# A change to a kernel

A Trainium2 kernel in raw Bass. Each change is traced through the code before it is run; then its result is given, and at the end why.

## The inputs

From the reference program:

~~~python
D_MODEL = 1024
BATCH = 1
SEQ = 2048
DEPTH = 1
CHUNK = 64
Q_BLOCK = 128
MLA_HEADS = 8
QK_NOPE_DIM = 64
QK_ROPE_DIM = 32
V_HEAD_DIM = 64
Q_LORA_RANK = 256
KV_LORA_RANK = 128
ROPE_THETA = 10000.0
ATTN_WIDTH = MLA_HEADS * V_HEAD_DIM
CONV_GROUPS = 8
CONV_DIM = D_MODEL // 2
CONV_WIDTH = 3
MIX_WIDTH = ATTN_WIDTH + CONV_DIM
IN_SIZES = (Q_LORA_RANK, KV_LORA_RANK, QK_ROPE_DIM, CONV_DIM, CONV_DIM, CONV_DIM)
IN_COLS = sum(IN_SIZES)
IN_OFFSETS = tuple(int(v) for v in np.cumsum(IN_SIZES)[:-1])
N_GROUPS = 4
EXPERTS_PER_GROUP = 8
N_EXPERTS = N_GROUPS * EXPERTS_PER_GROUP
TOP_K = 2
D_EXPERT = 256
DISPATCH_BLOCK = 128
N_MOD = 6
RMS_EPS = 1e-6
NEG_INF = -1e30
kernel_name = 'hymba_mla_shortconv_hmoe_adaln_block'
~~~

## The kernel

This version passes the check below. Parts that the changes do not touch are left out, as marked.

~~~python
import math
from contextlib import ExitStack
import numpy as np
import concourse.bass as bass
from concourse import mybir
P = 128
F32 = mybir.dt.float32
F32R = mybir.dt.float32r
BF16 = mybir.dt.bfloat16
I32 = mybir.dt.int32
ALU = mybir.AluOpType
ACT = mybir.ActivationFunctionType
AX = mybir.AxisListType
D = 1024
KD = D // P
S = 2048
NT = S // P
# ... lines 18 to 20 left out
HEADS = 8
# ... lines 22 to 24 left out
VD = 64
# ... lines 26 to 44 left out
C_ID, C_ONE, C_TRI, C_FOLD = 0, 128, 256, 384
# ... lines 46 to 83 left out
class Steps:
    def __init__(self, eng, sem):
        self.eng, self.sem, self.count, self.last = eng, sem, {}, None
        self.it, self.per, self.base = None, {}, {}
    def __call__(self, ins, sem=None):
        sem = sem or self.sem
        ins.then_inc(sem, 1)
        self.count[sem.name] = self.count.get(sem.name, 0) + 1
        self.last = sem
    def wait(self):
        if self.last is not None:
            n = self.count[self.last.name]
            self.eng.wait_ge(self.last, n if self.it is None else self.it * self.per[self.last.name] + n)
    def enter(self, it, per):
        self.it, self.per, self.base, self.last = it, {s.name: n for s, n in per.items()}, dict(self.count), None
    def leave(self, trips):
        self.wait()
        for k, n in self.count.items():
            made = n - self.base.get(k, 0)
            assert made == self.per.get(k, 0), (k, made)
            self.count[k] = n + made * (trips - 1)
        self.it, self.last = None, None
def hold(eng, sem, value, passed):
    eng.wait_ge(sem, value)
    eng.sem_inc(passed, 1)
# ... lines 109 to 126 left out
LATE_W = 4 * D // LATE
# ... lines 128 to 131 left out
def project(nc, T, st):
    with ExitStack() as ctx:
        sb = lambda name, shape, dt=F32: ctx.enter_context(nc.sbuf_tensor(name, shape, dt))
        sem = lambda name: st["done_sems"].append(ctx.enter_context(nc.semaphore(name))) or st["done_sems"][-1]
        cst, cols, modc, csil, g1row, g2row, fgrow, cs, qn, kvn, KR, mix_dram, mod_dram = (st[k] for k in (
# ... lines 137 to 156 left out
        bank = ctx.enter_context(nc.psum_tensor("pbank", [P, 8, 512], F32))
# ... lines 158 to 171 left out
        dve_step = sem("dve_step0")
# ... lines 173 to 178 left out
        def made(n, user):
# ... lines 180 to 193 left out
        def _(sp):
# ... lines 195 to 215 left out
            for dst, src in small:
                sp.dma_start(dst, src).then_inc(ld_small, 16)
# ... lines 218 to 232 left out
            sp.dma_start(wuq[:, :, 0:HEADS * QKD], q).then_inc(ld_up, 16)
            sp.dma_start(wuq[:, :, HEADS * QKD:], q[:, :, 0:QKD]).then_inc(ld_up, 16)
            for w, name, more in ((wuk, "w_uk", 1), (wuv, "w_uv", 2)):
                src = T[name].rearrange("l p n -> p (l n)")
                sp.dma_start(w[:, 0:HEADS * NOPE], src).then_inc(ld_up, 16)
                sp.dma_start(w[:, HEADS * NOPE:], src[:, 0:more * NOPE]).then_inc(ld_up, 16)
# ... lines 239 to 254 left out
        def _(po):
            def load_half(h, j):
                first, ks = 2 * D + h * LATE_W, slice(j * KD // 2, (j + 1) * KD // 2)
                po.dma_start(wmod[:, ks], w_ada[:, ks, first:first + LATE_W]).then_inc(ld_wmod[j], 16)
# ... lines 259 to 345 left out
        def _(ve):
# ... lines 347 to 351 left out
            def angles(n):
# ... lines 353 to 355 left out
                V.wait()
                V(ve.tensor_copy(posf, posi[:, at(n)]))
                V.wait()
                V(ve.tensor_scalar(posf, posf, cst[:, C_FREQ:C_FREQ + 1], None, ALU.mult))
                V.wait()
                V(ve.tensor_scalar(turn, posf, 1 / TWO_PI, cst[:, C_TURN:C_TURN + 1], ALU.mult, ALU.add))
                V.wait()
                V(ve.tensor_scalar(turn, turn, ROUND, ROUND, ALU.add, ALU.subtract))
                for part in (PI_1, PI_2, PI_3, PI_4):
                    V.wait()
                    V(ve.scalar_tensor_tensor(posf, turn, -part, posf, ALU.mult, ALU.add))
                V.wait()
                V(ve.tensor_scalar(posf, posf, cst[:, C_PHASE:C_PHASE + 1], PI_IN, ALU.add, ALU.min))
                V.wait()
                V(ve.tensor_scalar(posf, posf, -PI_IN, None, ALU.max), angle_ready)
            def signs(n):
                ve.wait_ge(sines_done, n + 1)
                V(ve.tensor_scalar(cs[:, at(n)], cs[:, at(n)], cst[:, C_SIGN:C_SIGN + 1], None, ALU.mult))
                V.wait()
                V(ve.memset(cs[0:64, at(n)], 1.0))
            def x_means(n):
                if n < NG:
                    ve.wait_ge(x_squared, GT * (n + 1))
                    V.wait()
                    V(ve.tensor_scalar(sr[:], ss[:], 1 / D, EPS, ALU.mult, ALU.add))
                    V.wait()
# ... lines 382 to 389 left out
            def inverse(n, user, j, width):
                ve.wait_ge(product_done, made(n, user))
                V.wait()
                V(ve.tensor_scalar(rq[:, j], half_of(n, user), 1 / width, EPS, ALU.mult, ALU.add), dve_read)
                V.wait()
                V(ve.reciprocal(rq[:, j], rq[:, j]), inverse_ready)
            def gate_in(n, g):
                ve.wait_ge(product_done, made(n, f"c{g}"))
                ve.wait_ge(*read_by(n, f"u{g}"))
                V.wait()
                V(ve.tensor_copy(z[:, 0:TAPS - 1], halo[:, g]))
                V(ve.tensor_tensor(z[:, TAPS - 1:], half_of(n, f"c{g}"), uc[:], ALU.mult), dve_read)
                V.wait()
# ... lines 403 to 405 left out
                for i in (1, 0):
                    V.wait()
                    V(ve.scalar_tensor_tensor(t3[:], z[:, i:i + 512], tap(i), t3[:], ALU.mult, ALU.add))
            def gate_out(n, g):
                ve.wait_ge(product_done, made(n, f"b{g}"))
                if n * NCH + g >= 2:
                    ve.wait_ge(conv_stored[g % 2], 16 * ((n * NCH + g) // 2))
                V.wait()
                V(ve.tensor_tensor(conv[:, g % 2], half_of(n, f"b{g}"), t3[:], ALU.mult), conv_done)
            def late_half(h, j):
# ... lines 416 to 419 left out
                for k in range(j * KD // 2, (j + 1) * KD // 2):
                    V.wait()
                    last = half_used if (k + 1) % (KD // 2) == 0 else None
# ... lines 423 to 430 left out
            for j in range(2):
                a, w = acc[:, j, 0:D], wada[j]
                ve.wait_ge(ld_wada[j], 16)
                V.wait()
                V(ve.tensor_scalar(a, w[:, 0:D], csil[:, 0:1], None, ALU.mult))
                for k in range(1, KD):
                    V.wait()
# ... lines 438 to 442 left out
            V.wait()
            V(ve.tensor_tensor(modc[:, 0:16], bank[:, 6, 0:16], cols[:, 0:16], ALU.add))
            V.wait()
# ... lines 446 to 452 left out
            for n in range(NG):
                for s in range(SLICES):
# ... lines 455 to 465 left out
                    if s == 3:
                        x_means(n + 1)
                        ve.wait_ge(product_done, made(n, "kr"))
                        if n:
                            ve.wait_ge(conv_stored[1], 16 * n * NCH // 2)
                        V.wait()
# ... lines 472 to 481 left out
                    if s == 6:
                        ve.wait_ge(product_done, made(n, "fold"))
# ... lines 484 to 491 left out
        def _(act):
            A = Steps(act, silu_done)
# ... lines 494 to 499 left out
            def squares(n, tiles):
                if n < NG:
# ... lines 502 to 504 left out
                    for q in tiles:
                        A.wait()
                        A(act.activation(xsq, xt[:, q], ACT.Square, accum_out=ss[:, q:q + 1]), x_squared)
            def root_x(n):
                if n < NG:
                    act.wait_ge(x_mean, n + 1)
                    A(act.activation(rx[:], sr[:], ACT.Sqrt), x_root)
                    if n:
                        A.wait()
                        for q in range(GT):
                            A(act.activation(xt[:, q], xt[:, q], ACT.Identity, scale=rx[:, q:q + 1]), x_scaled)
            def copy_in(n, k):
                if n < NG:
# ... lines 518 to 522 left out
                    if n >= 2 and k == 0:
                        act.wait_ge(product_done, made(n - 2, USERS[-1]))
                    A.wait()
                    A(act.activation(hhi[:, n % 2, k], hf[:, k % 2], ACT.Copy), hi_done)
            def evacuate(n, user, to, j):
                act.wait_ge(product_done, made(n, user))
                A(act.activation(to, half_of(n, user), ACT.Copy))
                if n and j == 0:
                    act.wait_ge(product_done, made(n - 1, "sumkv"))
# ... lines 532 to 536 left out
            def copy_u(n, g):
                act.wait_ge(product_done, made(n, f"u{g}"))
                act.wait_ge(product_done, made(n, "sumq"))
# ... lines 540 to 575 left out
GQ = 4
GROUPS = NT // GQ
STEP_OF = [(g, kt) for g in range(GROUPS) for kt in range(GQ * (g + 1))]
STEPS_HEAD = len(STEP_OF)
CHUNK_OF = [(i, n) for i in range(NT) for n in range(i // GQ + 1)]
assert len(CHUNK_OF) == STEPS_HEAD
AHEAD = 20
LEAD = 1
TILE_END = [CHUNK_OF.index((i, i // GQ)) for i in range(NT)]
SPREAD = [TILE_END[GQ * (g + 1) - 1] + 2 - AHEAD for g in range(GROUPS)]
SPREAD_AT = {m % STEPS_HEAD: (g, m < 0) for g, m in enumerate(SPREAD)}
MAXIMA_AHEAD = sum(c < AHEAD for c in TILE_END)
GROUPS_AHEAD = sum(m < 0 for m in SPREAD)
# ... lines 589 to 599 stand in the diff
        sb = lambda name, shape, dt=F32: ctx.enter_context(nc.sbuf_tensor(name, shape, dt))
        sem = lambda name: ctx.enter_context(nc.semaphore(name))
        cst, cols, cs, qn, kvn, KR, mix_dram = (st[k] for k in (
# ... lines 603 to 610 stand in the diff
        raw = sb("raw", [P, 2, 512])
        wuq, wuk, wuv = (st[k] for k in ("wuq", "wuk", "wuv"))
        wq, wk = sb("wq", [P, 2, KQ, P]), sb("wk", [P, 2, NOPE])
        cmax, nmax = sb("cmax", [P, 2, 4]), sb("nmax", [P, NT])
        bank = ctx.enter_context(nc.psum_tensor("tbank", [P, 8, 512], F32))
        scores, plain, outp, made, spread = bank[:, 0:2], bank[:, 2:4], bank[:, 4:6], bank[:, 6], bank[:, 7]
        rope_ready, rows_act, rope_rest, filled = (sem(n) for n in ("rope_ready", "rows_act", "rope_rest", "filled"))
# ... lines 618 to 626 stand in the diff
        dve_step, passed_pool = sem("dve_step2"), st["passed_pool"]
        block = ctx.enter_context(nc.Block())
        def key_cols(i, n):
            return min(512, (i + 1) * P - n * 512)
# ... lines 631 to 639 stand in the diff
            return sum(chunk_at(k)[0] in TILE_END for k in range(m))
        @block.sync
        def _(sp):
            for k in range(2):
# ... lines 644 to 651 stand in the diff
                for b in range(2):
                    for g in range(GROUPS):
                        sp.wait_ge(divided, hp * 2 * GROUPS + (b * GROUPS + g + 4))
                        sp.dma_start(mix_dram[VD * b:VD * (b + 1), bass.ds(hp, 1), g * 512:(g + 1) * 512],
                                     on[:, (g + 1) % 2:(g + 1) % 2 + 1]).then_inc(stored[(g + 1) % 2], 16)
            sp.wait_ge(stored[0], 16 * (HEADS * GROUPS // 2 + 1))
            sp.wait_ge(stored[1], 16 * HEADS * GROUPS // 2)
        @block.tensor
        def _(pe):
            def make(c, b):
                n = c // 2
                if c % 2 == 0:
                    ins = pe.matmul(made[0:NOPE], wk[:, b], kvn[:, n * 512:(n + 1) * 512], start=True, stop=True)
# ... lines 665 to 675 left out
            def plain_scores(chunk, b, seq):
                i, n = CHUNK_OF[chunk]
                w = key_cols(i, n)
                if not (isinstance(seq, int) and seq < 2):
                    pe.wait_ge(plain_read, seq - 1)
                pe.matmul(plain[:, chunk % 2, 0:w], Qhi[0:QKD, b, i * P:(i + 1) * P],
                          Khi[0:QKD, b, n * 512:n * 512 + w], start=True, stop=True).then_inc(plain_done, 1)
            def spread_maxima(g, head):
                pe.wait_ge(diag_ready, head * NT + GQ * (g + 1))
                if not (isinstance(head, int) and g == 0):
                    pe.wait_ge(neg_copied, head * GROUPS + g)
                pe.matmul(spread, onesr[:], diag[:, g % 2], start=True, stop=True).then_inc(spread_done, 1)
            pe.wait_ge(weights_ready, 1)
# ... lines 689 to 696 left out
            for v in range(V_EARLY):
                pe.wait_ge(made_dve, V_EARLY_AFTER[v])
                make_values(v, 0, bank[:, V_EARLY_BANK[v]])
            pe.wait_ge(made_dve, 6)
            pe.wait_ge(rope_ready, 1)
            for chunk in range(AHEAD):
                i, n = CHUNK_OF[chunk]
                if i % GQ == 0 and n == 0:
                    pe.wait_ge(qlo_done, i // GQ + 1)
                plain_scores(chunk, 0, chunk)
                if chunk - AHEAD in SPREAD:
                    pe.wait_ge(made_dve, 8)
                    spread_maxima(SPREAD.index(chunk - AHEAD), 0)
            def score(m, b, head):
                g, kt = STEP_OF[m]
                j = first_tile(g, kt)
                out = scores[:, m % 2, j * P:512]
                q = slice(g * 512 + j * P, (g + 1) * 512)
                k = slice(kt * P, (kt + 1) * P)
                if kt == 0:
                    pe.wait_ge(neg_copied, head * GROUPS + (g + 1))
                if not (isinstance(head, int) and m < 2):
                    pe.wait_ge(exp_done, head * STEPS_HEAD + (m - 1))
                every = QKD + 1 + (GQ if kt >= GQ * g else 0)
                pe.matmul(out, Khi[0:every, b, k], Qhi[0:every, b, q], start=True, stop=False)
                pe.matmul(out, Klo[0:QKD, b, k], Qhi[0:QKD, b, q], start=False, stop=False)
                pe.matmul(out, Khi[0:QKD, b, k], Qlo[0:QKD, b, q], start=False, stop=True
                          ).then_inc(scores_done, 1)
            pe.wait_ge(rows_act, 8)
# ... lines 726 to 755 stand in the diff
                        else:
                            score(m + LEAD - STEPS_HEAD, 1 - b, nxt)
                        chunk, ahead = chunk_at(m)
                        i, n = CHUNK_OF[chunk]
                        if i % GQ == 0 and n == 0:
                            pe.wait_ge(qlo_done, (nxt if ahead else head) * 4 + (i // GQ + 1))
# ... lines 762 to 773 stand in the diff
                                pe.wait_ge(made_dve, nxt * 8 + c)
                            make(c, 1 - b)
                        if (b, m) in V_AT:
# ... lines 777 to 789 stand in the diff
            def weights(b, head):
                h = ROPE // 2
                at = head * QKD
                W(ve.tensor_copy(wq[:, b, :, 0:QKD], wuq[:, :, bass.ds(at, QKD)]))
                W(ve.tensor_copy(wq[:, b, :, QKD:QKD + h], wuq[:, :, bass.ds(at + (NOPE + h), h)]))
                W(ve.tensor_copy(wq[:, b, :, QKD + h:P], wuq[:, :, bass.ds(at + NOPE, h)]))
                W(ve.tensor_copy(wk[:, b], wuk[:, bass.ds(head * NOPE, NOPE)]), weights_ready)
            def part(c, b, head):
                n = c // 2
                at = slice(n * 512, (n + 1) * 512)
                if c % 2 == 0:
                    ve.wait_ge(khi_done, head * 4 + (n + 1))
                    W(ve.tensor_tensor(Klo[0:NOPE, b, at], made[0:NOPE], Khi[0:NOPE, b, at].bitcast(F32),
                                       ALU.subtract), made_dve)
                else:
                    ve.wait_ge(made_done, head * 8 + (c + 1))
                    ve.wait_ge(qlo_done, head * 4 + max(n - 1, 0))
                    W.wait()
                    W(ve.tensor_tensor(qf[0:QKD, n % 2], made[0:QKD], cs[0:QKD, at], ALU.mult))
                    W(ve.tensor_tensor(turned_q[NOPE:QKD], made[QKD:P], cs[QKD:P, at], ALU.mult), made_dve)
                    W.wait()
                    W(ve.tensor_tensor(qf[NOPE:QKD, n % 2], qf[NOPE:QKD, n % 2], turned_q[NOPE:QKD], ALU.add),
                      qf_ready)
            def maximum(chunk, seq):
                i, n = CHUNK_OF[chunk]
                last = chunk == TILE_END[i]
                w = key_cols(i, n)
                ve.wait_ge(plain_done, seq + 1)
                if last:
                    W(ve.memset(plain[0:64, chunk % 2, w - 64:w], -BIG))
                    W.wait()
# ... lines 821 to 828 stand in the diff
                    W.wait()
                W(ve.reciprocal(rs[:, r * P:(r + 1) * P], raw[VD:P, g % 2, r * P:(r + 1) * P]))
                if r == 3:
                    p = (g + 1) % 2
                    ve.wait_ge(stored[p], (head * 2 + (g + 1) // 2) * 16)
                    W.wait()
                    W(ve.tensor_tensor(on[:, p], raw[0:VD, g % 2], rs[:], ALU.mult), divided)
            def rope_low(b):
                ve.wait_ge(rope_ready, b + 1)
                W(ve.tensor_tensor(Klo[NOPE:QKD, b], KR[NOPE:QKD], Khi[NOPE:QKD, b].bitcast(F32), ALU.subtract), rope_rest)
            weights(0, 0)
            W(ve.tensor_copy(onesr[:], cst[:, C_ONE:C_ONE + P]))
            rope_low(0)
            for n in range(4):
                at = slice(n * 512, (n + 1) * 512)
                ve.wait_ge(khi_done, n + 1)
                W(ve.tensor_tensor(Klo[0:NOPE, 0, at], bank[0:NOPE, n], Khi[0:NOPE, 0, at].bitcast(F32),
                                   ALU.subtract), made_dve)
            for n in range(4):
                at = slice(n * 512, (n + 1) * 512)
                ve.wait_ge(made_done, 4 + n + 1)
                ve.wait_ge(qlo_done, max(n - 1, 0))
                W.wait()
                W(ve.tensor_tensor(qf[0:QKD, n % 2], bank[0:QKD, 4 + n], cs[0:QKD, at], ALU.mult))
                W(ve.tensor_tensor(turned_q[NOPE:QKD], bank[QKD:P, 4 + n], cs[QKD:P, at], ALU.mult), made_dve)
# ... lines 854 to 859 stand in the diff
                        maximum(chunk, chunk)
            W(ve.memset(outp[:, 1], 1.0), out_set)
# ... lines 862 to 869 stand in the diff
                        maximum(chunk_at(m)[0], hp * 2 * STEPS_HEAD + (b * STEPS_HEAD + AHEAD + m))
                        if m == 0:
                            W.wait()
                            weights(1 - b, hp * 2 + (b + 1))
                        if PART_AT.get(m - KEYS_AFTER, 1) % 2 == 0:
# ... lines 875 to 880 stand in the diff
                    if b == 0:
                        W.wait()
                W.leave(HEADS // 2)
            for r in range(4):
                divide(r, GROUPS - 1, HEADS - 1)
        @block.scalar
        def _(act):
            A = Steps(act, exp_done)
            def part(c, b, head):
                n = c // 2
                at = slice(n * 512, (n + 1) * 512)
                if c % 2 == 0:
                    act.wait_ge(made_done, head * 8 + (c + 1))
                    A(act.activation(Khi[0:NOPE, b, at], made[0:NOPE], ACT.Copy), khi_done)
                else:
                    act.wait_ge(qf_ready, head * 4 + (n + 1))
# ... lines 897 to 903 stand in the diff
                A(act.activation(Qhi[QKD:QKD + 1, b, g * 512:(g + 1) * 512], spread[QKD:QKD + 1], ACT.Copy),
                  neg_copied)
            def copy_out(g, head):
                act.wait_ge(out_done, head * GROUPS + (g + 2))
                act.wait_ge(divided, head * GROUPS + (g + 2))
                A(act.activation(raw[:, g % 2], outp[:, g % 2], ACT.Copy), out_free)
            below = slice(QKD, QKD + 1 + GQ)
            def rope(b):
                A(act.activation(Khi[NOPE:QKD, b], KR[NOPE:QKD], ACT.Copy), rope_ready)
            def mask_rows(b, g):
                for k, parts in enumerate((Khi, Qhi)):
                    A(act.activation(parts[below, b, g * 512:(g + 1) * 512], qf[below, k], ACT.Copy), rows_act)
            rope(0)
            for n in range(4):
                at = slice(n * 512, (n + 1) * 512)
                act.wait_ge(made_done, n + 1)
                A(act.activation(Khi[0:NOPE, 0, at], bank[0:NOPE, n], ACT.Copy), khi_done)
            act.wait_ge(ld_rows, 32)
            for n in range(4):
                part(2 * n + 1, 0, 0)
# ... lines 924 to 943 stand in the diff
                        if PART_AT.get(m - QUERIES_SPLIT_AFTER, 0) % 2:
                            part(PART_AT[m - QUERIES_SPLIT_AFTER], 1 - b, hp * 2 + (b + 1))
                        if (b, m - 1) in V_AT:
                            copy_values(V_AT.index((b, m - 1)), hp + b)
                        if m - 1 in SPREAD_AT:
                            g, ahead = SPREAD_AT[m - 1]
                            copy_maxima(g, 1 - b if ahead else b, hp * 2 + (b + ahead))
            copy_out(GROUPS - 1, HEADS - 1)
        @block.gpsimd
        def _(po):
            def rest(n, b, head):
                at = slice(n * 512, (n + 1) * 512)
# ... lines 956 to 980 stand in the diff
    with ExitStack() as ctx:
        sb = lambda name, shape, dt=F32: ctx.enter_context(nc.sbuf_tensor(name, shape, dt))
        sem = lambda name: ctx.enter_context(nc.semaphore(name))
        cst, cols, modc, g1row, g2row, logits, mix_dram, mod_dram, x2_dram, xs_dram = (st[k] for k in (
            "cst", "cols", "modc", "g1row", "g2row", "logits", "mix_dram", "mod_dram", "x2_dram", "xs_dram"))
        macc = sb("macc_all", [P, LATE_HALVES, 512])
        NR = NGRP + NEXP
        wout = sb("wout", [P, 2 * NCH, D])
        whi, wlo = sb("whi", [P, 2 * NCH, D], F32R), sb("wlo", [P, 2 * NCH, D], F32R)
        mhi, mlo = sb("mhi", [P, 2, 2 * NCH, P], F32R), sb("mlo", [P, 2, 2 * NCH, P], F32R)
        wr, wrs = sb("wr", [P, KD, NR]), sb("wrs", [P, KD, NR])
        shift = sb("shift", [P, KD, P])
        rbias = sb("rbias", [P, NR])
# ... lines 994 to 998 left out
        bank = ctx.enter_context(nc.psum_tensor("mbank", [P, 8, 512], F32))
# ... lines 1000 to 1015 left out
        passed, passed_pool = st["passed"], st["passed_pool"]
# ... lines 1017 to 1145 left out
        def _(ve):
# ... lines 1147 to 1185 left out
            def step(t, b):
                last = isinstance(t, int) and t == NT - 1
# ... lines 1188 to 1218 left out
            for k in range(2 * NCH):
                ve.wait_ge(whi_ready, k + 1)
                ve.scalar_tensor_tensor(wlo[:, k], wout[:, k], cols[:, R_AO + k:R_AO + k + 1], whi[:, k].bitcast(F32),
                                        ALU.mult, ALU.subtract).then_inc(wlo_ready, 1)
# ... lines 1223 to 1231 left out
        def _(act):
# ... lines 1233 to 1238 left out
            def mixers_in(t, b):
                hold(act, ld_mixed[b], uses(t, b) + 16, passed)
                hold(act, conv_done, t - 1 if not isinstance(t, int) or t >= 2 else 0, passed)
                act.activation(mhi[:, b], mixed[:, b], ACT.Copy).then_inc(mhi_ready, 1)
# ... lines 1243 to 1251 left out
            def step(t, b):
                last = isinstance(t, int) and t == NT - 1
# ... lines 1254 to 1282 left out
def route(nc, T, st):
    with ExitStack() as ctx:
        sb = lambda name, shape, dt=F32: ctx.enter_context(nc.sbuf_tensor(name, shape, dt))
        sem = lambda name: ctx.enter_context(nc.semaphore(name))
        cst, logits, gates, rank, marks, rounds = (st[k] for k in (
# ... lines 1288 to 1298 left out
        bank = ctx.enter_context(nc.psum_tensor("rbank", [P, 2, 512], F32))
        dve_step, less_best, group_exp, pair_less, pair_exp = (sem(n) for n in (
# ... lines 1301 to 1308 left out
        def _(ve):
            V = Steps(ve, dve_step)
            def do(ins, sem=None):
                V(ins, sem)
                V.wait()
# ... lines 1314 to 1372 left out
        def _(act):
            act.wait_ge(less_best, 1)
            act.activation(gexp[:], g1[:], ACT.Exp).then_inc(group_exp, 1)
            act.wait_ge(pair_less, 1)
            act.activation(dexp[:], dexp[:], ACT.Exp).then_inc(pair_exp, 1)
# ... lines 1378 to 1387 left out
def experts(nc, T, st):
    with ExitStack() as ctx:
        sb = lambda name, shape, dt=F32: ctx.enter_context(nc.sbuf_tensor(name, shape, dt))
        sem = lambda name: ctx.enter_context(nc.semaphore(name))
        cst, modc, rank, marks, rounds, xs_dram, x2_dram, g2row = (st[k] for k in (
# ... lines 1393 to 1411 left out
        bank = ctx.enter_context(nc.psum_tensor("ebank", [P, 8, 512], F32))
# ... lines 1413 to 1423 left out
        dve_step, dump_ready = sem("dve_step5"), sem("dump_ready")
        passed, passed_pool = st["passed"], st["passed_pool"]
# ... lines 1426 to 1493 left out
        def _(pe):
# ... lines 1495 to 1542 left out
            pe.sem_inc(turned, 6)
            pe.sem_inc(up_done, 2)
            pe.sem_inc(down_b, 2)
# ... lines 1546 to 1572 left out
        def _(ve):
# ... lines 1574 to 1587 left out
            def split_down(q, b, r):
                ve.wait_ge(dhi_ready, r * NEXP + q * 2 + (b + 1))
                ve.tensor_tensor(dlo[:, b], wd[:, b], dhi[:, b].bitcast(F32), ALU.subtract).then_inc(dlo_ready, 1)
            def middle(q, b, r):
# ... lines 1592 to 1601 left out
                ve.tensor_tensor(alo[:, b], aT[:], ahi[:, b].bitcast(F32), ALU.subtract).then_inc(mlp_step, 1)
# ... lines 1603 to 1614 left out
            ve.sem_inc(dlo_ready, 2)
            ve.sem_inc(mlp_step, 3)
            ve.sem_inc(turn_dve, 1)
            ve.sem_inc(yb_done, 1)
            ve.sem_inc(ya_done, 1)
            ve.tensor_scalar(dump_b[:], cst[0:CAPB, C_DUMP:C_DUMP + NEXP], float(P), None, ALU.add
                             ).then_inc(dump_ready, 1)
            with ve.Fori(0, n_rounds) as r:
                ve.wait_ge(table_summed, r * 3)
                ve.wait_ge(dve_step, r * TABLE_STEPS)
# ... lines 1625 to 1628 left out
                ve.tensor_scalar(rank[:], rank[:], float(-CAP), None, ALU.add).then_inc(dve_step, 1)
# ... lines 1630 to 1633 left out
                for j, (tab, psum, dump, row, dest, gate) in enumerate((
# ... lines 1635 to 1638 left out
                    ve.wait_ge(dve_step, r * TABLE_STEPS + n)
                    ve.tensor_copy(tab[:].rearrange("p k e -> p (k e)"), psum[:, 0:MARKS * NEXP]).then_inc(dve_step, 1)
                    n += 1
                    if j:
                        for b in range(2):
                            half = slice(b * CAPB, (b + 1) * CAPB)
                            ve.tensor_copy(tab_c[half], bank[half, 5, 0:2 * NEXP].rearrange(
                                "p (k q c) -> p k q c", k=2, c=2)[:, :, :, b]).then_inc(dve_step, 1)
                        n += 2
                    ve.wait_ge(dve_step, r * TABLE_STEPS + n)
                    ve.wait_ge(yb_done if j else ya_done, r * NEXP + 1)
                    ve.tensor_tensor(gate[:], tab[:, 3], tab[:, 4], ALU.add).then_inc(dve_step, 1)
                    src = tab_c if j else tab
                    ve.scalar_tensor_tensor((slot_b if j else slot_a)[:], src[:, 0], float(P), src[:, 1], ALU.mult,
                                            ALU.add).then_inc(table_ready, 1)
                    ve.scalar_tensor_tensor(row[:], mark, 0.0, dump, ALU.is_equal, ALU.mult).then_inc(dve_step, 1)
                    ve.wait_ge(dve_step, r * TABLE_STEPS + (n + 2))
                    ve.tensor_tensor(gate[:], gate[:], tab[:, 5], ALU.add).then_inc(dve_step, 1)
                    ve.tensor_tensor(row[:], row[:], in_tile, ALU.add).then_inc(dve_step, 1)
                    n += 4
                    ve.wait_ge(dve_step, r * TABLE_STEPS + n)
# ... lines 1660 to 1686 left out
        def _(act):
            n_rounds = load_rounds(act)
            def copy_in(k, at, lo, n):
                return act.activation(xT[:, k, at], turn[:, 1, lo:lo + n], ACT.Identity,
                                      scale=modc[:, 24 + k:25 + k], bias=modc[:, 16 + k:17 + k])
# ... lines 1692 to 1701 left out
            def split_down(q, b, r):
                act.wait_ge(down_b, r * NEXP + q * 2 + (b + 1))
                hold(act, ld_wd[b], r * (PAIRS * 16) + q * 16 + 16, passed)
                act.activation(dhi[:, b], wd[:, b], ACT.Copy).then_inc(dhi_ready, 1)
# ... lines 1706 to 1710 left out
            act.sem_inc(turn_act, 1)
# ... lines 1712 to 1727 left out
def combine(nc, T, st, out):
    with ExitStack() as ctx:
        sb = lambda name, shape, dt=F32: ctx.enter_context(nc.sbuf_tensor(name, shape, dt))
        sem = lambda name: ctx.enter_context(nc.semaphore(name))
# ... lines 1732 to 1738 left out
        squared, scale, normed = sem("squared6"), sem("scale6"), sem("normed")
# ... lines 1740 to 1753 left out
        def _(act):
# ... lines 1755 to 1760 left out
            for t in range(NT):
# ... lines 1762 to 1764 left out
                act.activation(stat[:, t, 2:3], stat[:, t, 1:2], ACT.Sqrt).then_inc(scale, 1)
        @block.vector
        def _(ve):
# ... lines 1768 to 1774 left out
            for t in range(NT):
                if t + 1 < NT:
                    mean(t + 1)
                ve.wait_ge(scale, t + 1)
# ... lines 1779 to 1782 left out
def program(nc, T, out):
    with ExitStack() as whole:
# ... lines 1785 to 1788 left out
        st = {"done_sems": [], "cst": keep("cst", [P, C_SMALL]), "cols": keep("cols", [P, 96]), "modc": keep("modcol", [P, 32]),
# ... lines 1790 to 1793 left out
        st["passed"], st["passed_pool"] = (whole.enter_context(nc.semaphore(n)) for n in ("passed", "passed_pool"))
# ... lines 1795 to 1812 left out
def kernel(**inputs):
# ... lines 1814 to 1818 left out
    T = {n[3:]: nc.dram_tensor(n, a.shape, mybir.dt.from_np(a.dtype), kind="ExternalInput").ap()
# ... lines 1820 to 1824 left out
~~~

## The check

Each version is built for the chip and then run in the instruction-level simulator with its race detector on. The run must end, and the outputs must be finite and agree with the reference within bounds. A version can fail by a data race, a semaphore race, a deadlock, NaN or inf, wrong values, a read of memory that it has not written, or a refusal by the build. The simulator fills memory that was never written with NaN and refuses most reads of bytes that still belong to an earlier tile. The race detector takes semaphore waits and drains, with what follows from them, as order. Queue order serves between TensorE's matmuls and transposes, except in the row-tile case below; on another engine it does not order a compute instruction's write after an earlier compute instruction's read, whatever the distance. It also counts as data races, when nothing orders them, two engines on one PSUM bank and 32-partition quadrant, reads included; two matmuls from different row tiles of one tiling mode into one bank and quadrant; and two Pool instructions in which different Q7 cores both read or both write the same 16 partitions, the cores being counted from each operand's start partition. A wait on an engine's compute instruction covers its earlier compute instructions. Most reads of SBUF or PSUM bytes last written under another tensor's name are refused, padding included.

## Change 1, to the kernel above

~~~diff
--- before.py
+++ after.py
@@ -589,11 +589,13 @@
 PART_AT = {2 + 3 * c: c for c in range(8)}
 KEYS_AFTER, QUERIES_SPLIT_AFTER, QUERIES_REST_AFTER = 1, 2, 3
 V_PARTS = NT // 4
-V_AT = [(1, STEPS_HEAD - NT + 4 * (v + 1)) if v < V_PARTS - 1 else (0, 1) for v in range(V_PARTS)]
+LAG = 2
+RING = 4
+V_AT = [(1, STEPS_HEAD - NT + 4 * (v + 1) + LAG) if v < V_PARTS - 1 else (0, LAG + 1) for v in range(V_PARTS)]
 V_EARLY = V_PARTS - 1
 V_EARLY_AFTER, V_EARLY_BANK = (1, 2, 5), (0, 1, 4)
 DIVIDE_AT = {m: (g, r) for g, steps in ((GROUPS - 1, (6, 7, 8, 10)), (0, (12, 13, 14, 16)),
-                                        (1, (18, 19, 20, 22)), (2, (28, 29, 30, 31)))
+                                        (1, (18, 19, 20, 22)), (2, (29, 30, 32, 33)))
              for r, m in enumerate(steps)}
 def attend(nc, T, st):
     with ExitStack() as ctx:
@@ -603,8 +605,9 @@
             "cst", "cols", "cs", "qn", "kvn", "KR", "mix_dram"))
         Qhi, Qlo = sb("Qhi", [P, 2, S], F32R), sb("Qlo", [P, 2, S], F32R)
         Khi, Klo = sb("Khi", [P, 2, S], F32R), sb("Klo", [P, 2, S], F32R)
-        VV = sb("VV", [P, NT, 4, VD])
-        probs = sb("probs", [P, 4 * 512])
+        VVhi, VVlo = sb("VVhi", [P, NT, 4, VD], F32R), sb("VVlo", [P, NT, 4, VD], F32R)
+        phi, plo = sb("phi", [P, RING, 512], F32R), sb("plo", [P, RING, 512], F32R)
+        probs = KR[:].rearrange("p (r n) -> p r n", r=RING)
         qf, turned_q = sb("qf", [P, 2, 512]), sb("turned_q", [P, 512])
         diag, onesr = sb("diag", [P, 2, 512], F32R), sb("onesr", [P, P], F32R)
         rs, on = sb("rs", [VD, 512]), sb("on", [VD, 2, 512])
@@ -618,9 +621,10 @@
         weights_ready, made_done, vmade_done, made_dve, v_copied = (sem(n) for n in (
             "weights_ready", "made_done", "vmade_done", "made_dve", "v_copied"))
         ld_rows, exp_done, out_set = sem("ld_rows"), sem("exp_done"), sem("out_set")
+        phi_done, plo_done, v_lowered = sem("phi_done"), sem("plo_done"), sem("v_lowered")
         khi_done, qf_ready, qhi_done, qlo_done = (sem(n) for n in ("khi_done", "qf_ready", "qhi_done", "qlo_done"))
-        plain_done, plain_read, max_ready, diag_ready, spread_done, neg_copied = (sem(n) for n in (
-            "plain_done", "plain_read", "max_ready", "diag_ready", "spread_done", "neg_copied"))
+        plain_done, plain_read, diag_ready, spread_done, neg_copied = (sem(n) for n in (
+            "plain_done", "plain_read", "diag_ready", "spread_done", "neg_copied"))
         scores_done, out_done, out_free, divided = (sem(n) for n in (
             "scores_done", "out_done", "out_free", "divided"))
         stored = [sem("on_stored0"), sem("on_stored1")]
@@ -631,9 +635,7 @@
         def first_tile(g, kt):
             return max(kt - GQ * g, 0)
         def step_of(ap, m):
-            if m == STEPS_HEAD - 1:
-                return ap[:, 3 * 512:3 * 512 + P]
-            return ap[:, m % 3 * 512 + first_tile(*STEP_OF[m]) * P:(m % 3 + 1) * 512]
+            return ap[:, m % RING, first_tile(*STEP_OF[m]) * P:]
         def chunk_at(m):
             return (m + AHEAD) % STEPS_HEAD, m + AHEAD >= STEPS_HEAD
         def maxima_before(m):
@@ -644,8 +646,8 @@
                 sp.dma_start(qf[QKD:QKD + 1 + GQ, k], T["consts"][QKD:QKD + 1 + GQ, C_ROWS + k * 512:C_ROWS + (k + 1) * 512]
                              ).then_inc(ld_rows, 16)
             sp.sem_inc(stored[0], 16)
-            sp.sem_inc(out_done, 1)
             sp.sem_inc(divided, 2)
+            sp.sem_inc(plo_done, RING)
             for s in st["done_sems"]:
                 sp.sem_clear(s)
             with sp.Fori(0, HEADS // 2) as hp:
@@ -726,30 +728,37 @@
             pe.wait_ge(made_dve, 8)
             pe.wait_ge(qlo_done, 4)
             pe.wait_ge(rope_rest, 1)
-            pe.wait_ge(filled, 2)
-            pe.wait_ge(v_copied, V_EARLY)
+            pe.wait_ge(filled, 5)
+            pe.wait_ge(v_lowered, V_EARLY)
             for m in range(LEAD):
                 score(m, 0, 0)
+            def heads_values(v, kt, b):
+                return v[:, kt, 2 * b:2 * b + 2].rearrange("p c d -> p (c d)")
+            def value_low(m, b, first):
+                g, kt = STEP_OF[m]
+                last = kt == GQ * (g + 1) - 1
+                pe.wait_ge(plo_done, first + (m + 1 + RING))
+                ins = pe.matmul(outp[:, g % 2, first_tile(g, kt) * P:512], heads_values(VVhi, kt, b),
+                                step_of(plo, m), start=False, stop=last)
+                if last:
+                    ins.then_inc(out_done, 1)
+            pe.wait_ge(out_set, 1)
             with pe.Fori(0, HEADS // 2) as hp:
                 for b in range(2):
                     head = hp * 2 + b
                     nxt = hp * 2 + (b + 1)
                     def value(m):
                         g, kt = STEP_OF[m]
-                        pe.wait_ge(exp_done, hp * 2 * STEPS_HEAD + (b * STEPS_HEAD + m + 1))
+                        pe.wait_ge(phi_done, hp * 2 * STEPS_HEAD + (b * STEPS_HEAD + m + 1))
                         if kt == 0:
                             pe.wait_ge(out_free, head * GROUPS + g)
                         if b == 0 and m == 0:
-                            pe.wait_ge(v_copied, hp * V_PARTS + V_EARLY)
+                            pe.wait_ge(v_lowered, hp * V_PARTS + V_EARLY)
                         if b == 0 and (g, kt) == (GROUPS - 1, 4 * V_EARLY):
-                            pe.wait_ge(v_copied, hp * V_PARTS + V_PARTS)
-                        j = first_tile(g, kt)
-                        out = outp[:, g % 2, j * P:512]
-                        last = kt == GQ * (g + 1) - 1
-                        ins = pe.matmul(out, VV[:, kt, 2 * b:2 * b + 2].rearrange("p c d -> p (c d)"),
-                                        step_of(probs, m), start=kt == 0, stop=last)
-                        if last:
-                            ins.then_inc(out_done, 1)
+                            pe.wait_ge(v_lowered, hp * V_PARTS + V_PARTS)
+                        out = outp[:, g % 2, first_tile(g, kt) * P:512]
+                        pe.matmul(out, heads_values(VVhi, kt, b), step_of(phi, m), start=kt == 0, stop=False)
+                        pe.matmul(out, heads_values(VVlo, kt, b), step_of(phi, m), start=False, stop=False)
                     for m in range(STEPS_HEAD):
                         if m + LEAD < STEPS_HEAD:
                             score(m + LEAD, b, head)
@@ -762,12 +771,14 @@
                         plain_scores(chunk, 1 - b if ahead else b, hp * 2 * STEPS_HEAD + (b * STEPS_HEAD + AHEAD + m))
                         if m in PART_AT:
                             c = PART_AT[m]
+                            if b == 0 and c == 1:
+                                pe.wait_ge(v_lowered, hp * V_PARTS + V_PARTS)
                             if c == 0:
                                 pe.wait_ge(weights_ready, nxt + 1)
                                 if b == 0:
                                     pe.wait_ge(rows_act, 16)
                                     pe.wait_ge(rope_rest, 2)
-                                    pe.wait_ge(v_copied, hp * V_PARTS + V_PARTS)
+                                    pe.wait_ge(v_lowered, hp * V_PARTS + V_EARLY)
                                 else:
                                     pe.wait_ge(made_dve, nxt * 8)
                             else:
@@ -777,13 +788,21 @@
                             v = V_AT.index((b, m))
                             if v == 0:
                                 pe.wait_ge(made_dve, nxt * 8 + 8)
+                            elif v == V_PARTS - 1:
+                                pe.wait_ge(made_dve, nxt * 8 + 1)
                             else:
-                                pe.wait_ge(v_copied, hp * V_PARTS + (v if b == 0 else V_PARTS + v))
+                                pe.wait_ge(v_lowered, hp * V_PARTS + (V_PARTS + v))
                             make_values(v, hp + b)
                         value(m)
+                        if m >= LAG:
+                            value_low(m - LAG, b, hp * 2 * STEPS_HEAD + b * STEPS_HEAD)
+                        else:
+                            value_low(m - LAG + STEPS_HEAD, 1 - b, hp * 2 * STEPS_HEAD + (b - 1) * STEPS_HEAD)
                         if m in SPREAD_AT:
                             g, ahead = SPREAD_AT[m]
                             spread_maxima(g, nxt if ahead else head)
+            for m in range(STEPS_HEAD - LAG, STEPS_HEAD):
+                value_low(m, 1, (HEADS - 1) * STEPS_HEAD)
         @block.vector
         def _(ve):
             W = Steps(ve, dve_step)
@@ -821,8 +840,15 @@
                 W(ve.tensor_reduce(cmax[:, i % 2, n:n + 1], plain[:, chunk % 2, 0:w], AX.X, ALU.max), plain_read)
                 if last:
                     W.wait()
-                    W(ve.tensor_reduce(nmax[:, i:i + 1], cmax[:, i % 2, 0:n + 1], AX.X, ALU.max, negate=True),
-                      max_ready)
+                    W(ve.tensor_reduce(nmax[:, i:i + 1], cmax[:, i % 2, 0:n + 1], AX.X, ALU.max, negate=True))
+                    W.wait()
+                    W(ve.tensor_scalar(diag[:, i // GQ % 2, i % GQ * P:(i % GQ + 1) * P], cst[:, C_ID:C_ID + P],
+                                       nmax[:, i:i + 1], None, ALU.mult), diag_ready)
+            def lower_values(v, pair, src=made):
+                ve.wait_ge(v_copied, pair * V_PARTS + (v + 1))
+                at = slice(v * 4, (v + 1) * 4)
+                W(ve.tensor_tensor(VVlo[:, at, 0::2], src.rearrange("p (t c d) -> p t c d", c=2, d=VD),
+                                   VVhi[:, at, 0::2].bitcast(F32), ALU.subtract), v_lowered)
             def divide(r, g, head):
                 if r == 0:
                     ve.wait_ge(out_free, head * GROUPS + (g + 2))
@@ -854,6 +880,8 @@
                 W.wait()
                 W(ve.tensor_tensor(qf[NOPE:QKD, n % 2], qf[NOPE:QKD, n % 2], turned_q[NOPE:QKD], ALU.add),
                   qf_ready)
+                if 0 < n <= V_EARLY:
+                    lower_values(n - 1, 0, bank[:, V_EARLY_BANK[n - 1]])
                 for chunk in range(AHEAD):
                     if n == (2 if chunk < GQ else 3):
                         W.wait()
@@ -862,8 +890,9 @@
             rope_low(1)
             W.wait()
             with ve.Fori(0, HEADS // 2) as hp:
-                W.enter(hp, {dve_step: 2 * (3 + 4 + NT + GROUPS * 4), weights_ready: 2, made_dve: 16, qf_ready: 8,
-                             plain_read: 2 * STEPS_HEAD, max_ready: 2 * NT, divided: 2 * GROUPS})
+                W.enter(hp, {dve_step: 2 * (3 + 4 + 2 * NT + GROUPS * 4), weights_ready: 2, made_dve: 16, qf_ready: 8,
+                             plain_read: 2 * STEPS_HEAD, diag_ready: 2 * NT, divided: 2 * GROUPS,
+                             v_lowered: V_PARTS})
                 for b in range(2):
                     for m in range(STEPS_HEAD):
                         g, kt = STEP_OF[m]
@@ -875,6 +904,8 @@
                             part(PART_AT[m - KEYS_AFTER], 1 - b, hp * 2 + (b + 1))
                         if PART_AT.get(m, 0) % 2:
                             part(PART_AT[m], 1 - b, hp * 2 + (b + 1))
+                        if (b, m - 1) in V_AT:
+                            lower_values(V_AT.index((b, m - 1)), hp + b)
                         if m in DIVIDE_AT:
                             d, r = DIVIDE_AT[m]
                             divide(r, d, hp * 2 + (b - 1 if d == GROUPS - 1 else b))
@@ -897,7 +928,7 @@
                     A(act.activation(Qhi[0:QKD, b, at], qf[0:QKD, n % 2], ACT.Copy), qhi_done)
             def copy_values(v, pair, src=made):
                 act.wait_ge(vmade_done, pair * V_PARTS + (v + 1))
-                A(act.activation(VV[:, v * 4:(v + 1) * 4, 0::2],
+                A(act.activation(VVhi[:, v * 4:(v + 1) * 4, 0::2],
                                  src.rearrange("p (t c d) -> p t c d", c=2, d=VD), ACT.Copy), v_copied)
             def copy_maxima(g, b, head):
                 act.wait_ge(spread_done, head * GROUPS + (g + 1))
@@ -924,20 +955,28 @@
                 if n < V_EARLY:
                     copy_values(n, 0, bank[:, V_EARLY_BANK[n]])
                 mask_rows(0, n)
+                v, k = (VVhi, VVlo)[n % 2], n // 2 * 2 + 1
+                A(act.activation(v[:, :, k], cst[:, C_ONE:C_ONE + VD].unsqueeze(1).to_broadcast([P, NT, VD]), ACT.Copy,
+                                 scale=1.0 - n % 2), filled)
+            A(act.activation(plo[:, RING - LAG:].rearrange("p r (a n) -> p (r a) n", n=P),
+                             cst[:, C_ONE:C_ONE + P].unsqueeze(1).to_broadcast([P, LAG * 4, P]), ACT.Copy, scale=0.0), filled)
             rope(1)
             for g in range(GROUPS_AHEAD):
                 copy_maxima(g, 0, 0)
             for n in range(4):
                 mask_rows(1, n)
             act.wait_ge(out_set, 1)
+            act.wait_ge(rope_rest, 2)
             with act.Fori(0, HEADS // 2) as hp:
                 for b in range(2):
                     for m in range(STEPS_HEAD):
                         g, kt = STEP_OF[m]
                         j = first_tile(g, kt)
                         act.wait_ge(scores_done, hp * 2 * STEPS_HEAD + (b * STEPS_HEAD + m + 1))
+                        act.wait_ge(plo_done, hp * 2 * STEPS_HEAD + (b * STEPS_HEAD + m + 1))
+                        A(act.activation(step_of(phi, m), scores[:, m % 2, j * P:512], ACT.Exp), phi_done)
                         A(act.activation(step_of(probs, m), scores[:, m % 2, j * P:512], ACT.Exp), exp_done)
-                        if kt == 0:
+                        if kt == LAG:
                             copy_out((g - 1) % GROUPS, hp * 2 + (b if g else b - 1))
                         if PART_AT.get(m - KEYS_AFTER, 1) % 2 == 0:
                             part(PART_AT[m - KEYS_AFTER], 1 - b, hp * 2 + (b + 1))
@@ -956,25 +995,17 @@
                 hold(po, qhi_done, head * 4 + (n + 1), passed_pool)
                 po.tensor_tensor(Qlo[0:QKD, b, at], qf[0:QKD, n % 2], Qhi[0:QKD, b, at].bitcast(F32), ALU.subtract
                                  ).then_inc(qlo_done, 1)
-            def diagonal(i, head):
-                hold(po, max_ready, head * NT + (i + 1), passed_pool)
-                po.tensor_scalar(diag[:, i // GQ % 2, i % GQ * P:(i % GQ + 1) * P], cst[:, C_ID:C_ID + P],
-                                 nmax[:, i:i + 1], None, ALU.mult).then_inc(diag_ready, 1)
+            def prob_low(m, count):
+                hold(po, exp_done, count, passed_pool)
+                po.tensor_tensor(step_of(plo, m), step_of(probs, m), step_of(phi, m).bitcast(F32), ALU.subtract
+                                 ).then_inc(plo_done, 1)
             for n in range(4):
                 rest(n, 0, 0)
-                if n == 0:
-                    for k in (1, 3):
-                        po.memset(VV[:, :, k], 1.0).then_inc(filled, 1)
-                        po.wait_ge(filled, k // 2 + 1)
             po.wait_ge(qlo_done, 4)
-            for i in range(MAXIMA_AHEAD):
-                diagonal(i, 0)
             with po.Fori(0, HEADS // 2) as hp:
                 for b in range(2):
                     for m in range(STEPS_HEAD):
-                        chunk, ahead = chunk_at(m)
-                        if chunk in TILE_END:
-                            diagonal(TILE_END.index(chunk), hp * 2 + (b + ahead))
+                        prob_low(m, hp * 2 * STEPS_HEAD + (b * STEPS_HEAD + m + 1))
                         if PART_AT.get(m - QUERIES_REST_AFTER, 0) % 2:
                             rest(PART_AT[m - QUERIES_REST_AFTER] // 2, 1 - b, hp * 2 + (b + 1))
 def mix(nc, T, st):
~~~

### Trace

1. Hunks in order.
 - Constants: `LAG = 2`, `RING = 4`; V_AT moves to (1,30), (1,34), (1,38), (0,3); group 2's divides move to 29, 30, 32, 33.
 - Buffers: VV becomes `VVhi`/`VVlo` (F32R); `phi`/`plo` are rings of four slots; `probs` becomes a view of KR.
 - Semaphores: phi_done, plo_done, v_lowered are added and max_ready is removed.
 - `step_of` indexes m % 4.
 - SP: the preset of out_done is removed and plo_done is preset by 4.
 - PE: waits move from v_copied to v_lowered; `value` issues two matmuls; `value_low` issues a third, 2 steps late, plus a tail of two.
 - DVE: builds diag itself, and adds `lower_values`.
 - ACT: writes VVhi, the constant columns and two plo slots, runs two Exps per step, and calls `copy_out` at kt == 2.
 - Pool: `prob_low` replaces `diagonal` and the memsets.

2. Space. VV 16 KiB becomes 32 KiB. probs 8 KiB becomes phi + plo 16 KiB. Growth is 24 KiB per partition. The outer tensors' sizes (C_SMALL and the `keep` list) are left out, so the total cannot be formed; it stays a risk and no more.

3. KR as scratch. Does an Exp overwrite KR while it is still needed? KR is read by ACT `rope(0)`, `rope(1)` and by DVE `rope_low(0)`, `rope_low(1)`. ACT now runs `act.wait_ge(rope_rest, 2)` before the loop, which covers DVE's reads. ACT's own reads are covered because rope_low(1) waited `rope_ready, 2`, which `rope(1)` raises. The view has 4 × 512 = 2048 columns, as wide as the row that rope copies. Closed.

4. Ring reuse, middle trip m = 10, slot 2. ACT writes phi slot 2 after scores_done 11. PE issues score(10) in trip 9, behind value(8) and value_low(7) of earlier work; value(6), PE's last read of phi slot 2, was issued in trip 6. The Trainium skill states that matmuls complete in program order, so that read is finished. The probs slot needs prob_low(6): `plo_done >= 11` with preset 4 means seven Pool increments, m = 0 to 6. For plo slot 2, value_low(6) is in trip 8, ahead of score(10). Pool's write follows exp_done 11, hence follows it. STEPS_HEAD = 40 is divisible by 4, so slots carry across heads.

5. diag on DVE. Does overwriting diag[:, g%2] race with PE's spread of two groups earlier? The Pool version took its order through max_ready, from DVE, whose maximum waits plain_done. DVE still has `ve.wait_ge(plain_done, seq + 1)`, and the older spread_maxima precedes those chunks on PE. nmax is followed by `W.wait()`. Counts: cmax to nmax now lands on dve_step, giving 2·NT with chunk memsets NT; diag_ready takes NT per head. The dictionary entry `3 + 4 + 2 * NT + GROUPS * 4` per head holds weights 3, part 4, memsets 16, nmax 16, divide 16. It balances.

6. The made bank (6). V group 3 is made at (0,3), between part 0 (m=2) and part 1 (m=5). PE waits `made_dve, nxt * 8 + 1`, raised by DVE's Klo subtraction, which itself waited khi_done. Part 1 waits `v_lowered, hp * 4 + 4`. DVE lowers at m=4, after ACT's copy at m=4. Part 0 waits v_lowered hp·4+3, the groups made at 30, 34, 38. Group 0 made at (1,30) overwrites tiles 0 to 3; the last low read of tile 3, step 27, is in trip 29. This order holds, and no cyclic wait shows.

7. Early groups. Banks 0, 1, 4 are read by ACT and then by DVE `lower_values(n - 1, 0, ...)` for n = 1..3. PE's first score into banks 0 and 1 waits `v_lowered, V_EARLY` = 3. Bank 4's first value comes later still. So only groups 0, 1, 2, tiles 0 to 11, have values before the loop.

8. out_done without its preset. copy_out(3, head −1) waits −4 + 5 = 1. Who raises it? At hp = 0, b = 0, m = 1 the else branch calls value_low(39, 1, −40), and `last` holds for (3, 15), so it increments once. Its wait is −40 + 39 + 1 + 4 = 4, met by the preset of plo_done. At m = 0, value_low(38, 1, −40) waits 3, also met. No deadlock here; these two calls really execute in the first trip.

9. What do those two calls read? STEP_OF has 4 + 8 + 12 + 16 entries, so index 38 is (3, 14) and 39 is (3, 15). The moving operand is `step_of(plo, 38)`: slot 2, columns 256:512. Slots 2 and 3 are filled by `act.activation(plo[:, RING - LAG:]..., scale=0.0)`, under name plo, before `filled` reaches 5. That side is written.

10. The stationary operand is `heads_values(VVhi, 14, 1)` = VVhi[:, 14, 2:4], 128 columns. Block 3 is the ones column, written by the filling at n = 2 (`k = n // 2 * 2 + 1` = 3, VVhi). Block 2 is the value block of the odd head. Who writes it before trip 0? `copy_values` writes `VVhi[:, v * 4:(v + 1) * 4, 0::2]`, and tile 14 belongs to v = 3. Before the loop ACT calls copy_values only for `n < V_EARLY`, v = 0, 1, 2: tiles 0 to 11.

11. The call for v = 3 comes from `(b, m - 1) in V_AT`, V_AT[3] = (0, 3), so in ACT's m = 4, after PE's make_values at m = 3. PE reads tile 14 at m = 0 and tile 15 at m = 1, before it has even issued the matmul that makes them. Does a wait stop PE? The `v_lowered, hp * 4 + 4` waits are at PART_AT c = 1 (m = 5) and in value(36). Trip 0 has only v_lowered ≥ 3, already met. No other printed writer of VVhi exists: fills touch only k = 1 and 3, and Pool's memsets are gone.

12. Do the zeros in plo hide it? The read happens whatever the product. Unwritten bytes hold NaN, and NaN times 0 is NaN. If the bytes were used by `project`, whose tensors were released, they were last written under another name and the read is refused. For later hp, tiles 14 and 15 hold the previous pair's values until m = 3, so only hp = 0 fails.

13. Same dummy calls, PSUM side: start=False onto bank 5, memset to 1.0 by DVE. With written bits clear the matmul overwrites and the ones rows could give 0, hence an infinite reciprocal in `divide`; the bits rest on left-out matmuls (outp[:, 1] was also bank 5 for early queries, started there). It is secondary, as the operand read comes first.

14. Ranking. The certain event on every schedule is PE's first value_low, hp = 0, b = 0, m = 0, loading VVhi[:, 14, 2], 64 columns nobody has written. Space is an unsummed risk at build. Should the simulator let the bytes pass as NaN, the symptom would be NaN in bank 5. The forecast is an unwritten or stale read in the first trip.

Verdict before the run: it reads memory that it has not written, or goes out of bounds (chance of passing: 5 in 100).

### Result

The version read memory that it had not written, or went out of bounds.

~~~text
RuntimeError: Attempt to read data for sbuf tensor VVhi (id: 43) accessed memory that's potentially conflicting with
  - wslhi (line 134, 
~~~

## Trying a fix

Steps 10 to 12 found this fault. The message's id 43 belongs to VVhi, its line 134 to wslhi, and `project` defines `sb` there; after that it is cut. A repair must write the odd-head blocks of tiles 14 and 15 before `filled` lets PE start.

~~~diff
--- before.py
+++ after.py
@@ -729,5 +729,5 @@
             pe.wait_ge(qlo_done, 4)
             pe.wait_ge(rope_rest, 1)
-            pe.wait_ge(filled, 5)
+            pe.wait_ge(filled, 6)
             pe.wait_ge(v_lowered, V_EARLY)
             for m in range(LEAD):
@@ -961,4 +961,6 @@
             A(act.activation(plo[:, RING - LAG:].rearrange("p r (a n) -> p (r a) n", n=P),
                              cst[:, C_ONE:C_ONE + P].unsqueeze(1).to_broadcast([P, LAG * 4, P]), ACT.Copy, scale=0.0), filled)
+            A(act.activation(VVhi[:, NT - LAG:, 2], cst[:, C_ONE:C_ONE + VD].unsqueeze(1).to_broadcast([P, LAG, VD]),
+                             ACT.Copy, scale=0.0), filled)
             rope(1)
             for g in range(GROUPS_AHEAD):
~~~

`filled` now reaches 6, and PE waits for it, so both early `value_low` calls read zeros in block 2 and ones in block 3. `copy_values` rewrites those blocks after `vmade_done`, behind both reads. No space is added. The risk left is bank 5: the matmuls add zero to the memset ones only where written bits remain, likely from the early query matmul. A later fault may also have been hidden. A pass is likely. Chance of passing: 77 in 100.

The patched version stopped with an error in the simulator.

~~~text
RuntimeError: I-4454: start=False matmul into tbank outside an open accumulation group in that PSUM bank (none started, already stopped, or the data belongs to another group): missing start=True?
~~~

### A second try, on top of the first

The first cause was right and its fault is gone: the read of VVhi no longer stops the run, and a fault that it hid shows. Step 13 came near it. In the first trip `value_low` for steps 38 and 39 issues start=False into `outp[:, 1]`, bank 5. There only DVE's `memset` came last, which opens no accumulation group, and the early query group is likely stopped. Change 1 set this off by moving the closing matmul of a head into the next head. A repair must let PE open that group once: a start=True, stop=False matmul of ones over all 512 columns, which also replaces the memset as the nonzero seed. Its moving ones come from plo slot 0. Every later group is opened by `value` at kt == 0.

~~~diff
--- before.py
+++ after.py
@@ -729,6 +729,7 @@
             pe.wait_ge(qlo_done, 4)
             pe.wait_ge(rope_rest, 1)
-            pe.wait_ge(filled, 6)
+            pe.wait_ge(filled, 7)
             pe.wait_ge(v_lowered, V_EARLY)
+            pe.matmul(outp[:, 1], onesr[:], plo[:, 0], start=True, stop=False).then_inc(out_set, 1)
             for m in range(LEAD):
                 score(m, 0, 0)
@@ -743,5 +744,4 @@
                 if last:
                     ins.then_inc(out_done, 1)
-            pe.wait_ge(out_set, 1)
             with pe.Fori(0, HEADS // 2) as hp:
                 for b in range(2):
@@ -887,5 +887,4 @@
                         W.wait()
                         maximum(chunk, chunk)
-            W(ve.memset(outp[:, 1], 1.0), out_set)
             rope_low(1)
             W.wait()
@@ -963,4 +962,6 @@
             A(act.activation(VVhi[:, NT - LAG:, 2], cst[:, C_ONE:C_ONE + VD].unsqueeze(1).to_broadcast([P, LAG, VD]),
                              ACT.Copy, scale=0.0), filled)
+            A(act.activation(plo[:, 0].rearrange("p (a n) -> p a n", n=P),
+                             cst[:, C_ONE:C_ONE + P].unsqueeze(1).to_broadcast([P, 4, P]), ACT.Copy), filled)
             rope(1)
             for g in range(GROUPS_AHEAD):
~~~

The group in bank 5 is open when steps 38 and 39 add their zeros, and step 39 closes it; `divide` then sees 128 and stays finite. The `made_dve` wait at 8 covers DVE's last reads of bank 5. Pool rewrites plo slot 0 only after score(0), which follows the new matmul on PE. `filled` reaches 7. What remains is a fault later in the loop that both stops hid; a pass is likely. Chance of passing: 80 in 100.

The patched version passed the check.

The first patch's run confirms that the read of block 2 was cured; the second patch's run passes with bank 5 opened by PE. The message I-4454 names tbank but neither the bank nor the call; that bank 5 and head −1 are meant follows from the code and from this pass. Neither tests a hunk alone, and the patched version was not run on a chip. It cures both faults and gives up only the memset. ACT's `out_set` wait is now surplus, since score(0) follows the seed. That the early query group had stopped was a guess at left-out lines. "must write the odd-head blocks" and "must let PE open that group" are too strong: leaving out both calls for head −1 would serve, with `out_done` preset again.

## Why change 1 failed

Two rules decide the case. An operand of a matmul has to be written under its own name before it is read, whatever it is multiplied by; the check's text says that most reads of bytes last written under another tensor's name are refused. In the simulator a matmul with start=False and no further option, as `value_low` issues it here, needs an accumulation group open in its PSUM bank; this is the message of the first patch's run. The Trainium skill says why it matters: without a first matmul that clears the written bits, the sum depends on what earlier matmuls left, unless the bank was first set to 0; here it was set to 1.0.

Before the change `value` served only steps of its own head, behind `v_copied`, and opened each group at kt == 0. The preset of out_done stood in for head −1.

By the code a chip would lose nothing (not run): the products enter only bank 5, for head −1. The resulting `on[:, 0]` is overwritten by group 1 before it is stored. The first store, of `on[:, 1]`, needs divided 4: preset 2, the dummy, group 0. `start=kt == 0` rewrites bank 5 for group 1.

The trace in hindsight. The forecast was right about the first fault. Steps 10 and 11 decided it.

Step 4 is false in "behind value(8) and value_low(7)": trip 8 issues value_low(6), and value_low(7) follows score(10) in trip 9. Its conclusion stands, since PE last read phi slot 2 in trip 6.

Step 13 looked at the right calls but asked only about written bits. By the code, the simulator refused the first of them because no group was open, a fault that the operand read had hidden. The patched version drops the memset and seeds bank 5 with a start=True matmul, so data and written bits come from PE.

The patched version keeps the rings, so the build's space doubt of step 2 is settled too.

To carry over. When a software-pipelined loop adds a lagged call whose first trips reach back into a head that never ran, list every operand of those dummy calls, the stationary one included, and find who wrote it before trip 0. A zeroed moving operand does not make the other one readable. Ask also which matmul opened the accumulation group that they add to; a memset does not open one.
